# A change to a kernel

A Trainium2 kernel in raw Bass. Each change is traced through the code before it is run; then its result is given, and at the end why.

## The inputs

From the reference program:

~~~python
D_MODEL = 1024
BATCH = 1
SEQ = 512
DEPTH = 2
MIX_WIDTH = D_MODEL
A_HEADS = 4
A_HEAD_DIM = MIX_WIDTH // 2 // A_HEADS
A_WIDTH = A_HEADS * A_HEAD_DIM
B_HEADS = 4
B_HEAD_DIM = MIX_WIDTH // 2 // B_HEADS
B_WIDTH = B_HEADS * B_HEAD_DIM
IN_AB = A_WIDTH + 2 * B_WIDTH
CONV_WIDTH = 31
POOL_WINDOWS = (2, 4, 8, 16)
C_GROUPS = len(POOL_WINDOWS)
C_GROUP_DIM = D_MODEL // C_GROUPS
D_FF = int(math.ceil((8 * D_MODEL / 3) / 256) * 256)
N_EVEN = (DEPTH + 1) // 2
N_ODD = DEPTH // 2
RMS_EPS = 1e-6
LN_EPS = 1e-5
GRID_W = 64
CTX_LEN = 256
N_MIXERS = 2
BLOCK = 128
WINDOW = 128
HEAD_DIM = 64
A_HEADS_2 = D_MODEL // HEAD_DIM
A_KV_HEADS = max(1, A_HEADS_2 // 8)
B_HEADS_2 = D_MODEL // (2 * HEAD_DIM)
D_FF_2 = 4 * D_MODEL
N_MOD = 6
ROPE_BASE = 10000.0
SUBLN_EPS = 1e-5
NEG_INF = -1e30
DEEPNORM_ALPHA = (2 * DEPTH) ** 0.25
DEEPNORM_BETA = (8 * DEPTH) ** -0.25
N_A_LAYERS = (DEPTH + 1) // 2
N_B_LAYERS = DEPTH // 2
_drawn_inputs = setup_inputs
def setup_inputs(seed=0):
    out = dict(first_inputs(seed))
    for name, value in second_inputs(seed + 1).items():
        if name != "x":
            out[name + "_2"] = value
    return out
def setup_inputs(seed=0):
    import zlib
    import numpy as np
    out = dict(_drawn_inputs(seed))
    spreads = {}
    factors = {'conv_b': 3.7,
     'conv_ln_b': 7.282,
     'ctx_2': 3.409,
     'b_ada_2': 3.13,
     'a_wq_2': 5.403,
     'a_wk_2': 5.316,
     'a_sink_2': 8.0,
     'b_lq1_2': 64.0,
     'b_lk1_2': 64.0,
     'b_lq2_2': 8.0,
     'b_lk2_2': 64.0,
     'b_subln_g_2': 8.0}
    for name, (base, spread) in spreads.items():
        noise = np.random.default_rng([zlib.crc32(name.encode()), seed]).standard_normal(out[name].shape)
        drawn = base * np.exp(spread * noise) if base else spread * noise
        out[name] = __import__('jax').numpy.asarray(drawn.astype(out[name].dtype))
    for name, factor in factors.items():
        out[name] = (out[name] * factor).astype(out[name].dtype)
    return out
~~~

## The kernel

This version passes the check below. Parts that the changes do not touch are left out, as marked.

~~~python
import math
from contextlib import ExitStack
import numpy as np
import concourse.bass as bass
import concourse.mybir as mybir
F32 = mybir.dt.float32
F32R = mybir.dt.float32r
BF16 = mybir.dt.bfloat16
ALU = mybir.AluOpType
ACT = mybir.ActivationFunctionType
AX_X = mybir.AxisListType.X
P = 128
D = 1024
KT = D // P
T = 512
C = 256
TT = T + C
# ... lines 18 to 20 left out
QT = T // P
NTT = TT // P
DH = 64
# ... lines 24 to 35 left out
ADA_PAIRS = N_MOD * D // 512
RMS_EPS = 1e-6
LN_EPS = 1e-5
N_SMALL = 2
ALPHA = 4.0 ** 0.25
LAM_INIT = 0.8 - 0.6 * math.exp(-0.3)
SCALE = DH ** -0.5
NEG = -1e30
SUB_SCALE = 2.0 ** -40
SUB_CLAMP = 2.0 ** 40
LAM_CLAMP = 2.0 ** 100
SUB_OVER = 2.0 ** 48
Q_TILES = [*range(QT, NTT), *range(QT)]
# ... lines 49 to 54 stand in the diff
V_HALVES = {0: (0, 1), 1: (2,), 2: (3,), 3: (4,), 4: (5,), 5: (6,), 6: (7,)}
V_COPIES = {0: 2, 2: 3, 4: 4, 6: 5}
QK_BANKS = (2, 3, 4, 5, 0, 1)
TURNED_B = [[], [], [0], [1], [2], [3], [], [4], [5], [6, 7]]
EARLY = 6
NORM_BANK = (7, 2, 3, 7, 4, 5, 6, 7)
X_ONLY = [(0, T)]
X_CTX = [(0, T), (T, C)]
WOUT_BANK = (6, 7, 4, 5, 0, 1, 2, 3)
PF_BANK = (0, 1, 6, 7)
CONV_BANK = 2
GATES_AT = 14
LO_AT = {14: 0, 18: 1, 22: 2, 26: 3}
# ... lines 68 to 122 left out
def build(nc, ins, out):
    ctx = ExitStack()
    with ctx:
# ... lines 126 to 171 left out
        def sem(name):
            name = shared.get(name, (name, 0))[0]
            if name not in sems:
                sems[name] = ctx.enter_context(nc.semaphore(name))
            return sems[name]
        def when(name, count):
            return sem(name), count + shared.get(name, (name, 0))[1]
        def block_used(b):
            return when("w_used", 2 * b + 2)
        def z_ready(engine, bank):
            if bank in (4, 7):
                engine.wait_ge(*when("w_used", 2 * B_POOL + (1 if bank == 4 else 2)))
            else:
                engine.wait_ge(*when("map_done", 1 if bank in (0, 2, 6) else 2 if bank in (1, 3) else 3))
# ... lines 186 to 196 left out
        tmp = sb("tmp", [P, 4, TT])
# ... lines 198 to 222 left out
        sm = sb("sm", [P, 8, 8])
# ... lines 224 to 254 left out
        zhi = nc.alloc_sbuf_tensor_at("zhi", [P, QT, D], F32R, offset=arena_at)
        zlo = nc.alloc_sbuf_tensor_at("zlo", [P, QT, D], F32R, offset=arena_at + 4 * QT * D)
        assert 2 * QT * D <= H_END
        wins, at = carve(HALVES_END, 4, BANDW)
        eye, at = carve(at, BANDW)
        assert at <= HALVES_END + 4 * T
        ending = nc.alloc_sbuf_tensor_at("ending", [P, 2, 4, 2 * P], F32R, offset=arena_at + 4 * HALVES_END)
        arow, at = carve(HALVES_END + 4 * T, 2, 256)
        band = nc.alloc_sbuf_tensor_at("band", [P, 4, BANDW], F32R, offset=arena_at + 4 * at)
        edge = nc.alloc_sbuf_tensor_at("edge", [P, 4, 2, EDGE], F32R, offset=arena_at + 4 * (at + 4 * BANDW))
        icnt, at = carve(at + 4 * BANDW + 8 * EDGE, 4, 2 * EDGE)
        assert at <= ARENA - KT * CSIL - ADA_GROUP - 2
        O, O_END = carve(0, KT, TT)
        cosq, at = carve(HALVES_END, T)
# ... lines 269 to 275 stand in the diff
        ptA0, at = carve(O_END, 5, T)
        assert at <= H_END
        kd, at = carve(base, 2, TT)
        vA, at = carve(at, NTT, P)
        q01 = nc.alloc_sbuf_tensor_at("q01", [P, 2, TT], F32R, offset=arena_at + 4 * H_END)
        q23 = nc.alloc_sbuf_tensor_at("q23", [P, 2, TT], F32R, offset=arena_at + 4 * at)
# ... lines 282 to 287 stand in the diff
        probB2 = [tmp[:, 1, :], tmp[:, 3, :]]
        aT, at = carve(O_END, NTT, T)
        assert at <= H_END
        vB, at = carve(H_END, NTT, 256)
        assert at == HALVES_END
        q0 = nc.alloc_sbuf_tensor_at("q0", [P, KT, TT], F32R, offset=arena_at)
        at = base - 2 * P
        k012 = nc.alloc_sbuf_tensor_at("k012", [P, 3, TT], F32R, offset=arena_at + 4 * at)
        q1 = nc.alloc_sbuf_tensor_at("q1", [P, KT, 256], F32R, offset=arena_at + 4 * (at + 3 * TT))
        assert at + 3 * TT + KT * 256 <= ARENA
        qB = (q0[:, :, T:TT], q1[:, :, :])
        kB = [[k012[:, 0, :], k012[:, 1, :]], [k012[:, 2, :], rstd_r[:, :]]]
        k0_rows, _ = carve(base - 2 * P, 2, TT)
        def square(h):
            if h < 4:
                return X[:, 2 * h:2 * h + 2, T:TT]
            if h < EARLY:
                return k0_rows[:, h - 4, 0:T].rearrange("p (a n) -> p a n", a=2)
            return tmp[:, h - EARLY, 0:T].rearrange("p (a n) -> p a n", a=2)
        def one_of(h):
            return v("lq1", 7 - h, 32)
        def head_columns(early):
            return slice(0, EARLY * QT) if early else slice(EARLY * QT, 8 * QT)
        ps = ctx.enter_context(nc.psum_tensor("ps", [P, 8, 512], F32))
# ... lines 312 to 416 left out
        def _(pool):
# ... lines 418 to 514 left out
            for u in range(N_UNITS):
                pool.wait_ge(*when("denA", u + 1))
                prob = probA[u % 4][:, 1:1 + len(keys(UNITS[u][2])) * P]
                pool.tensor_scalar(prob, prob, sm[:, u % 8, 2:3], 1.0, ALU.mult, ALU.mult).then_inc(sem("pA"), 1)
                if u in TAKE_AT:
# ... lines 520 to 522 left out
                    pool.tensor_scalar(qs[4 * e + h][half], O[half, 4 * g + 2 * e + h // 2, :], 1.0, 1.0, ALU.mult,
                                       ALU.mult).then_inc(sem("qs_hi"), 1)
                    pool.wait_ge(*when("qs_hi", 8 * g + (4 * e + h + 1)))
                if u - 1 in TAKE_AT:
# ... lines 527 to 530 left out
                    pool.tensor_tensor(qs[4 * e + h][other], O[half, 4 * g + 2 * e + h // 2, :], qs[4 * e + h][half],
                                       ALU.subtract).then_inc(sem("qs"), 1)
                    pool.wait_ge(*when("qs", 8 * g + (4 * e + h + 1)))
                if u == KEYS_AT:
                    pool.tensor_scalar(kh[1], kd[:, 1, :], 1.0, 1.0, ALU.mult, ALU.mult).then_inc(sem("ks_hi"), 1)
                if u == KEYS_AT + 1:
                    pool.wait_ge(*when("ks_hi", 2))
                    pool.tensor_tensor(kl[1], kd[:, 1, :], kh[1], ALU.subtract).then_inc(sem("ks"), 1)
# ... lines 539 to 556 left out
            for h in range(EARLY):
# ... lines 558 to 563 left out
                head = O[:, h, 0:T].rearrange("p (a n) -> p a n", a=2)
# ... lines 565 to 575 left out
        def _(pe):
            def product(dst, cols, b, off, rhs, k, kn):
                mm = None
                for w, part in ((whi, 0), (whi, 1), (wlo, 0)):
                    for c, (c0, n) in enumerate(cols):
                        mm = pe.matmul(dst[c], w[:, b % RING, off:off + P], rhs(k, part, c0, n),
                                       start=(k == 0 and w is whi and part == 0), stop=(k == kn - 1 and w is wlo))
# ... lines 583 to 602 left out
            def quarters(bank, cols, src, k):
                n = sum(n for _, n in cols) // 4
                for q in range(4):
                    mm = pe.matmul(ps[32 * q:32 * q + 32, bank, 0:n], ones[:, 0:32], src[:, q * n:(q + 1) * n],
                                   start=(k == 0), stop=(k == KT - 1), skip_group_check=True)
                return mm
            def spread(bank, cols, src):
                n = sum(n for _, n in cols) // 4
                for q in range(4):
                    a, z = q * n, (q + 1) * n
                    for c0, c1 in ((a, z),) if a // 512 == (z - 1) // 512 else ((a, 512), (512, z)):
                        mm = pe.matmul(psf[:, bank * 512 + c0:bank * 512 + c1], ident[:, 32 * q:32 * q + 1].to_broadcast([P, P]),
                                       src[:, c0 - a:c1 - a], start=True, stop=True, skip_group_check=True)
                return mm
            def norm_squares(name, cols):
                for k in range(KT):
                    pe.wait_ge(*when(f"{name}_sq", k + 1))
                    quarters(SQUARES[name], cols, tmp[:, k % 4, :], k).then_inc(sem(f"{name}_sum"), 1)
# ... lines 621 to 684 left out
            def conv_squares(heads):
                for h in heads:
                    pe.wait_ge(*when("csq", h + 1))
                    for q in range(4):
                        mm = pe.matmul(ps[32 * q:32 * q + 32, norm_bank(h), 0:P], ones[:, 0:32], tmp[:, h, q * P:(q + 1) * P],
# ... lines 690 to 698 left out
            def wout(tiles, first, end):
                for j in tiles:
                    b = B_WOUT + j // 2
                    for k in range(first, end):
# ... lines 703 to 707 left out
                        for w, a in ((hi, Ahi), (hi, Alo), (lo, Ahi)):
                            mm = pe.matmul(ps[:, WOUT_BANK[j], :], w[:, at:at + P], a[:, k, 0:T],
                                           start=(k == 0 and w is hi and a is Ahi), stop=(k == KT - 1 and w is lo))
# ... lines 711 to 761 left out
            def ada_rows(name, e, turn, pairs):
                pe.wait_ge(*when(f"{name}_acc", ADA_SUMS * pairs + ADA_SUMS // 2 * (e + 1)))
                for c in range(2):
                    for src in range(2):
                        at = ADA_GROUP * (2 * c + src)
                        mm = pe.matmul(ps[at:at + ADA_GROUP, 6, e * P:(e + 1) * P], one_row[:, 2 - turn:2 - turn + ADA_GROUP],
                                       tmp[:, 2 * e + src, T + c * P:T + (c + 1) * P], start=(turn == 0 and e == 0),
# ... lines 769 to 787 left out
            def swiglu(f, name, ready):
# ... lines 789 to 793 left out
                def down(i, at, slot, more, copies=None):
                    pe.wait_ge(*when(f"{name}_h", 2 * i + 2))
                    for m in range(KT):
                        down_job(name, i, more + SPLITS[at], at, m, h_rhs(slot), X_ONLY, 2)
                        if m == 1 and copies is not None:
# ... lines 799 to 831 left out
            def pool_squares(k):
                pe.wait_ge(*when("n3_sq", k + 1))
                for t in range(QT):
                    mm = pe.matmul(ps[32 * t:32 * t + 32, 7, 0:P], ones[:, 0:32], tmp[:, k % 4, t * P:(t + 1) * P],
# ... lines 836 to 841 left out
            def pool_features(g, tiles):
                for t in tiles:
                    for k in range(2):
                        for a, w in ((Ahi, whi), (Alo, whi), (Ahi, wlo)):
                            at = g // 2 * HALF + k * 512 + g % 2 * 256
                            mm = pe.matmul(psf[:, t * D + g * 256:t * D + (g + 1) * 256], a[:, 2 * g + k, t * P:(t + 1) * P],
                                           w[:, B_POOL % RING, at:at + 256], start=(k == 0 and a is Ahi and w is whi),
                                           stop=(k == 1 and w is wlo), skip_group_check=True)
                return mm
            def pool_windows(j):
                g = j // 2
                for s, first, n, moving in ((1, 0, 2 * P + EDGE, band[:, g, 0:2 * P + EDGE]), (0, 0, 2 * P, ending[:, 0, g, :]),
                                            (2, 2 * P - EDGE, 2 * P + EDGE, band[:, g, P - EDGE:3 * P]),
                                            (3, 2 * P, 2 * P, ending[:, 1, g, :])):
                    for z in (zhi, zlo):
                        mm = pe.matmul(ps[:, Z_TAKEN[j], first:first + n], z[:, s, j * P:(j + 1) * P], moving,
                                       start=(s == 1 and z is zhi), stop=(s == 3 and z is zlo), skip_group_check=True)
# ... lines 859 to 878 left out
            pool_features(2, (3,))
            pool_features(3, (3,)).then_inc(sem("w_used"), 1)
            pe.wait_ge(*when("bands", 46))
            for j in range(KT):
                if j % 4 == 0:
                    pe.wait_ge(*when("z_lo", j + 4))
                pool_windows(j).then_inc(sem("pool_done"), 1)
            norm_squares("n4", X_ONLY)
            swiglu(1, "ff1", "n4_out")
            norm_squares("n5", X_ONLY)
            pe.wait_ge(*when("context_out", 1))
            columns("kvA_done", [(SPLITS[B_KV], B_KV)], X_CTX, [[ps[:, 4, :], ps[:, 5, 0:C]], [ps[:, 6, :], ps[:, 7, 0:C]]], "n5_out")
            pe.wait_ge(*when("w_split", SPLITS[B_KV + 2]))
# ... lines 892 to 898 stand in the diff
                bank = 2 * (j % 4)
                for k in range(KT):
                    if j % 2 == 0 and k % 4 == 0:
                        pe.wait_ge(*when("w_split", SPLITS[b] + k // 4 + 1))
# ... lines 903 to 908 stand in the diff
            query_tile(0)
            pe.wait_ge(*when("kvA_evac", 3))
            for t in range(NTT):
                mm = pe.transpose(psf[:, 4 * 512 + t * P:4 * 512 + (t + 1) * P], vT[:, t * P:(t + 1) * P], ident[:, :])
# ... lines 913 to 919 stand in the diff
                at, ks = scores_at(u, n), keys(n)
                ends = [k for k in (ks[0], ks[-3]) if k != n] if n < QT else []
                high, low = kh[g], kl[g]
                pe.matmul(psf[:, at - 1:at], sink_rows[:, :], sink_parts[:, 8 * g + 4 * e + h:8 * g + 4 * e + h + 1], start=True,
                          stop=True, skip_group_check=True)
                cut = len(ks) * P - C
                def of_keys(part, first, last):
                    if len(ks) == 4:
                        k = part[:, 2 * P:TT] if n else part.rearrange("p (s c) -> p s c", c=C)[:, 0:3:2, :]
                        return pe.matmul(psf[:, at:at + 512], q, k, start=first, stop=last, skip_group_check=True)
                    mm = pe.matmul(psf[:, at + cut:at + cut + C], q, part[:, T:TT], start=first, stop=last, skip_group_check=True)
                    if n < QT:
                        mm = pe.matmul(psf[:, at:at + cut], q, part[:, ks[0] * P:ks[0] * P + cut], start=first, stop=last,
                                       skip_group_check=True)
                    return mm
                of_keys(high, True, False)
                for k in ends:
                    a = at + (k - ks[0]) * P
                    pe.matmul(psf[:, a:a + P], maskb[:, 0, :], maskb[:, 1 if k < n else 2, :], start=False,
                              stop=False, skip_group_check=True)
                return of_keys(low, False, True)
# ... lines 941 to 943 left out
            def window_turn(u):
                ks = keys(UNITS[u][2])
                pe.wait_ge(*when("pA", u + 1))
                pe.wait_ge(*when("ptA", u + 1))
                for t in range(len(ks)):
                    if t == 4:
                        pe.wait_ge(*when("ptA", u + 2))
                    mm = pe.transpose(turned(u, t), probA[u % 4][:, 1 + t * P:1 + (t + 1) * P], ident[:, :])
                mm.then_inc(sem("turnA"), 1)
            def window_values(four, part):
                g, _, n, _ = UNITS[4 * four]
                ks = keys(n)
                if part == 0:
                    pe.wait_ge(*when("ptA", 4 * four + 6))
                    pe.wait_ge(*when("oA", four + 1))
                for t in range(len(ks)):
                    if t // 2 == part:
                        heads = ptA[four % 2][:, t, :].rearrange("p (a h q) -> p h a q", a=2, h=2)
                        for h in range(2):
                            mm = pe.matmul(ps[DH * h:DH * h + DH, 6, 0:2 * P], vA[:, ks[t], DH * g:DH * g + DH], heads[:, h],
# ... lines 964 to 987 stand in the diff
                    window_values(four, part)
            dense("woA", B_WOA, X_CTX, "OA_split")
            pe.wait_ge(*when("woA_evac", 5))
            layernorm("l1", X_CTX, "woA_evac", 0)
            def mlp(l, name, cols, ready):
                B0 = B_ML[l]
                slots = 4 // len(cols)
                dsts = [[ps[:, j * len(cols) + c, 0:n] for c, (_, n) in enumerate(cols)] for j in range(2)]
                def up(i, at, more, ready=None):
                    columns(f"{name}_up", [(more + SPLITS[at], at)], cols, dsts, ready)
                def down(i, at, more, slot):
                    pe.wait_ge(*when(f"{name}_h", 2 * i + 2))
                    for m in range(KT):
# ... lines 1001 to 1051 left out
            def diff_step(st, last):
                key_products(st)
                def values_of(t, half=None):
                    if half != 1:
                        pe.wait_ge(*when("vB", 6 * st + t + 1))
                    for k in range(KT) if half is None else range(4 * half, 4 * half + 4):
                        for a, w in ((Ahi, whi), (Alo, whi), (Ahi, wlo)):
                            mm = pe.matmul(ps[:, 6 + t % 2, 0:256], a[:, k, t * P:(t + 1) * P],
                                           w[:, (B_QKV + 2) % RING, k * 256:(k + 1) * 256],
                                           start=(k == 0 and a is Ahi and w is whi), stop=(k == KT - 1 and w is wlo))
# ... lines 1062 to 1069 left out
                for u in range(10):
# ... lines 1071 to 1090 left out
                    if u == 7 and last:
                        heads_sums(range(EARLY), 7)
                    if u == 8 and last:
                        heads_turned(range(EARLY), 7)
# ... lines 1095 to 1101 left out
            def heads_sums(heads, bank):
                for h in heads:
                    if h < EARLY:
                        pe.wait_ge(*when("oB_early", 3 * h + 3))
                    else:
                        pe.wait_ge(*when("oB_sq", h - EARLY + 1))
                    for t in range(QT):
                        mm = pe.matmul(ps[32 * t:32 * t + 32, bank, 0:P], one_of(h), square(h)[:, t // 2, t % 2 * P:t % 2 * P + P],
                                       start=(h == heads[0]), stop=(h == heads[-1]), skip_group_check=True)
                mm.then_inc(sem("oB_ms"), 1)
            def heads_turned(heads, bank):
                pe.wait_ge(*when("oB_row", 1 if heads[0] == 0 else 2))
                rows = ident[:, :].rearrange("p (t h) -> p h t", t=QT)[:, heads[0]:heads[-1] + 1, :]
                pe.matmul(ps[:, bank, P:P + len(heads) * QT], std[:, 0:P], rows, start=True, stop=True,
# ... lines 1116 to 1127 left out
            for h in range(3, EARLY):
                head_scale(h)
            for k in range(KT):
# ... lines 1131 to 1142 left out
                if k == 1:
                    pe.wait_ge(*when("oB", 9))
                    heads_sums(range(EARLY, 8), 6)
                if k == 2:
                    heads_turned(range(EARLY, 8), 6)
                if k == 4:
                    pe.wait_ge(*when("oB_n", EARLY))
                    pe.wait_ge(*when("oB_r", 4))
                    for h in range(EARLY, 8):
# ... lines 1152 to 1159 left out
        def _(act):
            def copy(dst, src, scale=1.0):
                return act.activation(dst, src, ACT.Copy, scale=scale)
            def norm_squares(name, src, ready, before, each, width):
                act.preload_act_table(ACT.Sqrt)
                for k in range(KT):
# ... lines 1166 to 1171 left out
                    act.activation(tmp[:, k % 4, 0:width], src[:, k, 0:width], ACT.Square).then_inc(sem(f"{name}_sq"), 1)
# ... lines 1173 to 1176 left out
            def split_hi(name, src, ready, each, width):
                for k in range(KT):
                    act.wait_ge(*when(ready, each * (k + 1)))
                    copy(Ahi[:, k, 0:width], src(k)).then_inc(sem(f"{name}_hi"), 1)
            def normed(k):
                return tmp[:, k % 4, 0:T]
# ... lines 1183 to 1187 left out
            def split_hi_modulated(name, use, cols):
                for nth, part in enumerate(PASSES[name]):
                    for k in range(KT):
                        act.wait_ge(*when(f"{name}_m", len(part) * (nth * KT + k + 1)))
                        for c in part:
                            c0, n = cols[c]
                            mm = act.activation(Ahi[:, k, c0:c0 + n], tmp[:, k % 4, c0:c0 + n], ACT.Identity,
                                                bias=s2[:, use, k, c:c + 1])
                        mm.then_inc(sem(f"{name}_hi"), 1)
            def layernorm(name, cols, use):
                width = sum(n for _, n in cols)
                act.wait_ge(*when(f"{name}_part", 1))
                copy(means[:, 0:width // 4], ps[:, PARTS[name], 0:width // 4]).then_inc(sem(f"{name}_parts"), 1)
                norm_squares(name, X, f"{name}_d", 0, len(cols), width)
                norm_std(name, width, 1)
                if use is not None:
# ... lines 1204 to 1213 left out
            for t, j in enumerate((2, 3, 6, 7)):
# ... lines 1215 to 1218 left out
                act.activation(tmp[:, t, 0:T], ps[:, j, :], ACT.Sigmoid).then_inc(sem("sig"), 1)
            act.wait_ge(*when("csm_done", 1))
            for c in range(2):
                copy(csm[:, :, c * P:(c + 1) * P], ps[:, 4 + c, :].rearrange("p (h e) -> p h e", h=HEADS_A)).then_inc(sem("csm"), 1)
            for h in range(HEADS_A):
# ... lines 1224 to 1228 left out
                copy(pf[:, h, :], ps[:, PF_BANK[h], :]).then_inc(sem("pf"), 1)
            def fourier_mid(h):
# ... lines 1231 to 1234 left out
                copy(zz[:, h % 2, :], psf[:, zb:zb + 1024]).then_inc(sem("z"), 1)
            def fourier_out(h):
                act.wait_ge(*when("y_done", h + 1))
                copy(Ahi[:, h, 0:T], ps[:, h % 2, :]).then_inc(sem("mix_hi"), 1)
            def conv_squared(heads):
                for h in heads:
                    act.wait_ge(*when("cd", h + 1))
                    act.activation(tmp[:, h, 0:T], conv[:, h, :], ACT.Square).then_inc(sem("csq"), 1)
# ... lines 1243 to 1247 left out
            def conv_out(heads):
                for h in heads:
                    act.wait_ge(*when("cy", h + 1))
                    act.activation(tmp[:, h, 0:T], conv[:, h, :], ACT.Silu, bias=v("conv_ln_b", h)).then_inc(sem("csilu"), 1)
                for h in heads:
                    act.wait_ge(*when("csilu", h + 1))
                    copy(Ahi[:, 4 + h, 0:T], tmp[:, h, 0:T]).then_inc(sem("mix_hi"), 1)
# ... lines 1255 to 1270 left out
            def swiglu(f, name):
                B0 = B_FF[f]
                def rows(b_a):
                    for e in range(2):
                        if b_a is None:
# ... lines 1276 to 1278 left out
                        copy(arow[:, e, :], ps[:, 6 + e, 0:256]).then_inc(sem(f"{name}_arow"), 1)
                def step(i, b, slot, first, shared_rows=False):
                    for j in range(2):
# ... lines 1282 to 1287 left out
                        act.activation(tmp[:, 2 + j, 0:T], ps[:, j, :], ACT.Silu).then_inc(sem(f"{name}_silu"), 1)
                    if shared_rows:
                        act.wait_ge(*block_used(b + 3))
                        copy(arow[:, 0, :], ps[:, 6, 0:256]).then_inc(sem(f"{name}_arow"), 1)
                    for j in range(2):
                        act.wait_ge(*when(f"{name}_mul", 2 * i + j + 1))
                        copy(hhi[:, slot, j, 0:T], tmp[:, j, 0:T]).then_inc(sem(f"{name}_hi"), 1)
# ... lines 1295 to 1306 left out
            for k in range(KT):
                act.wait_ge(*when("ff0_dfree", 8 * FF_IT + k + 1))
                copy(Ahi[:, k, 0:T], X[:, k, 0:T], v("mix_g", KT + k)).then_inc(sem("n3_hi"), 1)
                if k >= 4:
                    act.wait_ge(*when("n3_sum", k - 3))
                act.activation(tmp[:, k % 4, 0:T], X[:, k, 0:T], ACT.Square).then_inc(sem("n3_sq"), 1)
            act.wait_ge(*when("n3_sum", KT))
            copy(std[:, 0:P], ps[:, 7, 0:P]).then_inc(sem("n3_row"), 1)
            act.wait_ge(*when("n3_col", 1))
            act.activation(sm[:, 0, 0:QT], ps[:, 7, 0:QT], ACT.Sqrt, scale=1.0 / D, bias=epsr[:, 0:1]).then_inc(sem("n3_std"), 1)
            act.wait_ge(*when("n3_rstd", 1))
            for bank in Z_TAKEN:
                z_ready(act, bank)
                copy(zhi[:, bank // 2, bank % 2 * 512:bank % 2 * 512 + 512], ps[:, bank, :],
                     sm[:, 1, bank // 2:bank // 2 + 1]).then_inc(sem("z_hi"), 1)
# ... lines 1322 to 1331 left out
            copy(Ahi[:, :, T:TT], context[:, :, T:TT]).then_inc(sem("context_hi"), 1)
            copy(X[:, :, T:TT], X[:, :, T:TT], ALPHA).then_inc(sem("context_res"), 1)
            rms("n5", "ff1_dfree", 8 * FF_IT, split=False)
            split_hi_modulated("n5", 0, X_ONLY)
            def swap_halves(swap, slot, src, scale):
                for q in range(4):
                    mm = copy(swap[32 * q:32 * q + 32, slot, :], src[32 * (q ^ 1):32 * (q ^ 1) + 32, :], scale)
# ... lines 1339 to 1341 left out
            copy(maskb[:, 0, :], ident[:, :]).then_inc(sem("maskb"), 1)
            copy(maskb[:, 1:3, :], masks).then_inc(sem("maskb"), 1)
            for j in range(2):
# ... lines 1345 to 1348 left out
                bank = 4 + 2 * j
                copy(kd[:, j, T:TT], ps[:, bank + 1, 0:C])
                swap_halves(swapA, j, ps[:, bank, :], 1.0).then_inc(sem("kvA_swap"), 1)
            act.wait_ge(*block_used(B_KV + 1))
            copy(vT[:, 0:T], ps[:, 2, :])
            copy(vT[:, T:TT], ps[:, 3, 0:C]).then_inc(sem("kvA_evac"), 1)
            def take_keys(g):
                act.wait_ge(*when("kvA_evac", 2))
                copy(kh[g], kd[:, g, :]).then_inc(sem("ks_hi"), 1)
            def take_query(g, e, h):
                half = slice(DH * (h % 2), DH * (h % 2) + DH)
                copy(qs[4 * e + h][half], O[half, 4 * g + 2 * e + h // 2, :]).then_inc(sem("qs_hi"), 1)
            act.sem_inc(sem("ptA"), 2)
            act.sem_inc(sem("sA_free"), 2)
            def unit_exp(u):
                n = UNITS[u][2]
                W = len(keys(n)) * P
                a = scores_at(u, n) - 1
                c = sm[:, u % 8, :]
                act.wait_ge(*when("nmA", u + 1))
                act.wait_ge(*when("turnA", u + 1))
                act.activation(probA[u % 4][:, 0:W + 1], psf[:, a:a + W + 1], ACT.Exp, bias=c[:, 0:1],
# ... lines 1371 to 1387 stand in the diff
                if j in (1, 2):
                    act.wait_ge(*when("qA_evac", j))
                    for h in (2 * j - 2, 2 * j - 1):
                        take_query(0, 0, h)
            def take_turned(u):
                n, h = UNITS[u][2:]
                nk = len(keys(n))
                four = (4 + u % 2) * 512
                act.wait_ge(*when("turnA", u + 5))
                act.wait_ge(*when("oA_done", u // 4 + 1))
                if nk > 4:
                    copy(ptA[u // 4 % 2][:, 4, h * P:(h + 1) * P], psf[:, 7 * 512:7 * 512 + P])
# ... lines 1400 to 1411 stand in the diff
                copy(Ahi[:, k, :], O[:, k, :]).then_inc(sem("OA_hi"), 1)
            layernorm("l1", X_CTX, 1)
            def mlp(l, name, cols):
                B0 = B_ML[l]
                width = sum(n for _, n in cols)
                def step(i, b_u, slot, first):
                    for j in range(2):
                        if j:
                            act.wait_ge(*block_used(b_u))
                        else:
                            act.wait_ge(*when(f"{name}_up", i + 1))
                        if not first:
                            act.wait_ge(*when(f"{name}_mul", 2 * i + j - 1))
                        for c, (c0, n) in enumerate(cols):
                            mm = act.activation(tmp[:, 2 + j, c0:c0 + n], ps[:, j * len(cols) + c, 0:n], ACT.Relu)
                        mm.then_inc(sem(f"{name}_relu"), 1)
                    for j in range(2):
                        act.wait_ge(*when(f"{name}_mul", 2 * i + j + 1))
                        copy(hhi[:, slot, j, 0:width], tmp[:, j, 0:width]).then_inc(sem(f"{name}_hi"), 1)
# ... lines 1431 to 1439 left out
            def heads_row(nth):
                act.wait_ge(*when("oB_ms", nth))
                copy(std[:, 0:P], ps[:, 8 - nth, 0:P]).then_inc(sem("oB_row"), 1)
            def diff_step(st, last):
# ... lines 1444 to 1447 left out
                def query_hi(m):
                    act.wait_ge(*when("qkB", 4 * st + m + 3))
                    for t in range(2):
                        q_two = q_turned(m)[DH * t:DH * t + DH].rearrange("p (a n) -> p a n", a=2)
                        for half in range(2):
                            mm = copy(qB[m][DH * half:DH * half + DH, 2 * t:2 * t + 2, :], q_two)
                    mm.then_inc(sem("qkB_hi"), 1)
                def key_hi(m):
# ... lines 1456 to 1460 left out
                    for t in range(2):
                        mm = copy(kB[m][t][DH * t:DH * t + DH], k_turned(m)[DH * t:DH * t + DH])
# ... lines 1463 to 1467 left out
                swapped(ps[:, QK_BANKS[0], :], SCALE, 0)
                act.wait_ge(*block_used(b))
                swapped(ps[:, QK_BANKS[1], :], SCALE, 1)
# ... lines 1471 to 1476 left out
                def take_heads_values(t):
# ... lines 1478 to 1481 left out
                    copy(vB[:, t, :], ps[:, 6 + t % 2, 0:256]).then_inc(sem("vB"), 1)
                for t in range(V_FIRST):
                    take_heads_values(t)
                for u in range(10):
                    if u < 8:
                        act.wait_ge(*when("turnB", 8 * st + u + (2 if u < 2 else 1)))
                        for t in range(2):
                            a = 2 * t * 512 + P
                            c = sm[:, u % 4, :]
# ... lines 1491 to 1499 left out
                    for v_u in TURNED_B[u]:
# ... lines 1501 to 1503 left out
                        copy(aT[:, :, n * P:(n + 1) * P],
# ... lines 1505 to 1512 left out
            def head_hi(h):
                act.wait_ge(*when("oB_n", h + 1))
                copy(Ahi[:, h, 0:T], O[:, h, 0:T]).then_inc(sem("OB_hi"), 1)
# ... lines 1516 to 1518 left out
            for n in range(2):
                act.wait_ge(*when("oB_t", n + 1))
                act.activation(tmp[:, n, 0:T], tmp[:, n, 0:T], ACT.Square).then_inc(sem("oB_sq"), 1)
            heads_row(2)
            for h in range(3, EARLY):
                head_hi(h)
            heads_root(False)
            for h in range(EARLY, 8):
# ... lines 1527 to 1531 left out
        def _(dve):
# ... lines 1533 to 1535 left out
            def norm_rstd(name, width):
                dve.wait_ge(*when(f"{name}_std", 1))
                dve.reciprocal(inv[:, 0:width // 4], roots[:, 0:width // 4]).then_inc(sem(f"{name}_inv"), 1)
# ... lines 1539 to 1542 left out
            def rms(name, g):
                norm_rstd(name, T)
                for k in range(KT + 1):
                    if k < KT:
                        scaled(name, k, g, tmp[:, k % 4, 0:T]).then_inc(sem(f"{name}_y"), 1)
                    if k >= 1:
                        split_lo(f"{name}_out", f"{name}_hi", k - 1, tmp[:, (k - 1) % 4, 0:T], T)
            def modulated(name, nth, k, use, c, c0, n):
                if k >= 4 and c == PASSES[name][nth][0]:
                    dve.wait_ge(*when(f"{name}_out", nth * KT + k - 3))
                dve.scalar_tensor_tensor(out=tmp[:, k % 4, c0:c0 + n], in0=X[:, k, c0:c0 + n], scalar=s1[:, use, k, c:c + 1],
                                         in1=norm_scale(name, c0, n), op0=ALU.mult, op1=ALU.mult).then_inc(sem(f"{name}_m"), 1)
            def split_lo_modulated(name, nth, k, use, cols):
                dve.wait_ge(*when(f"{name}_hi", nth * KT + k + 1))
                for c in PASSES[name][nth]:
                    c0, n = cols[c]
                    mm = dve.scalar_tensor_tensor(out=Alo[:, k, c0:c0 + n], in0=tmp[:, k % 4, c0:c0 + n],
# ... lines 1560 to 1562 left out
            def layernorm(name, cols, use):
# ... lines 1564 to 1571 left out
                if use is not None:
# ... lines 1573 to 1632 left out
            def gated(t):
                dve.wait_ge(*when("sig", t + 1))
                dve.tensor_tensor(upad[:, t, PADC:PADC + T], ps[:, t % 2 + 4 * (t // 2), :], tmp[:, t, 0:T],
# ... lines 1636 to 1655 left out
            def inverse(h):
                dve.wait_ge(*when("cstd", h + 1))
                dve.reciprocal(conv_inv(h), conv_root(h)).then_inc(sem("crstd"), 1)
# ... lines 1659 to 1671 left out
            for tap in range(TAPS):
# ... lines 1673 to 1679 left out
                if tap == LAST_LO_AT:
                    for h in range(2):
                        split_lo("mix_out", "mix_hi", 4 + h, tmp[:, h, 0:T], T)
# ... lines 1683 to 1685 left out
            for h in range(2, 4):
                split_lo("mix_out", "mix_hi", 4 + h, tmp[:, h, 0:T], T)
# ... lines 1688 to 1696 left out
            def swiglu(f, name):
# ... lines 1698 to 1708 left out
                def ada_sums(p, pairs, e, at, after_block):
                    done = ADA_SUMS * pairs + ADA_SUMS // 2 * e
                    for k in range(KT):
# ... lines 1712 to 1715 left out
                        for src in range(2):
# ... lines 1717 to 1723 left out
                            else:
                                dve.wait_ge(*when(f"{name}_acc", done + (2 * k - 2 + src + 1)))
                                to = acc if k < KT - 1 else tmp[:, 2 * e + src, T:TT]
                                mm = dve.scalar_tensor_tensor(out=to, in0=row, scalar=c, in1=acc, op0=ALU.mult, op1=ALU.add)
                            mm.then_inc(sem(f"{name}_acc"), 1)
                def hidden(i, b_u, j, first=False):
# ... lines 1730 to 1736 left out
                    dve.tensor_tensor(tmp[:, j, 0:T], ps[:, 2 + j, :], tmp[:, 2 + j, 0:T], ALU.mult).then_inc(sem(f"{name}_mul"), 1)
                def hidden_lo(i, slot, j):
                    dve.wait_ge(*when(f"{name}_hi", 2 * i + j + 1))
                    dve.tensor_tensor(hlo[:, slot, j, 0:T], tmp[:, j, 0:T], hhi[:, slot, j, 0:T],
# ... lines 1741 to 1748 left out
                def step(i, b, slot, shared_columns=None, last=False):
                    for j in range(2):
                        hidden(i + 1, b + 2, j)
                    for m in range(KT):
# ... lines 1753 to 1755 left out
                        if m == 3 and shared_columns is not None:
# ... lines 1757 to 1786 left out
            dve.reciprocal(sm[:, 1, 0:QT], sm[:, 0, 0:QT]).then_inc(sem("n3_rstd"), 1)
            dve.wait_ge(*when("n3_rstd", 1))
            for n, bank in enumerate(Z_TAKEN):
                at = bank % 2 * 512
                dve.wait_ge(*when("z_hi", n + 1))
                dve.scalar_tensor_tensor(out=zlo[:, bank // 2, at:at + 512], in0=ps[:, bank, :], scalar=sm[:, 1, bank // 2:bank // 2 + 1],
                                         in1=zhi[:, bank // 2, at:at + 512], op0=ALU.mult, op1=ALU.subtract).then_inc(sem("z_lo"), 1)
# ... lines 1794 to 1855 left out
            def rotate(dst, src, scale, half, plain_sem, rot_sem, out_sem):
                dve.scalar_tensor_tensor(out=dst, in0=src, scalar=scale, in1=cosq, op0=ALU.mult,
                                         op1=ALU.mult).then_inc(sem(plain_sem[0]), 1)
                dve.tensor_tensor(half, half, sinq, ALU.mult).then_inc(sem(rot_sem[0]), 1)
                dve.wait_ge(*when(plain_sem[0], plain_sem[1]))
                dve.wait_ge(*when(rot_sem[0], rot_sem[1]))
                dve.tensor_tensor(dst, dst, half, ALU.add).then_inc(sem(out_sem), 1)
            def move(dst, src):
                return dve.tensor_scalar(dst, src, 1.0, None, ALU.mult)
            for j in range(2):
                dve.wait_ge(*when("kvA_swap", j + 1))
                rotate(kd[:, j, 0:T], ps[:, 4 + 2 * j, :], 1.0, swapA[:, j, :], ("kvA_cos", j + 1), ("kvA_sin", j + 1), "kvA_evac")
            dve.wait_ge(*when("vA_done", 1))
            dve.tensor_copy(vA.rearrange("p t d -> p (t d)"), psf[:, 4 * 512:4 * 512 + TT]).then_inc(sem("vA"), 1)
            def take_keys(g):
                dve.wait_ge(*when("ks_hi", g + 1))
                dve.tensor_tensor(kl[g], kd[:, g, :], kh[g], ALU.subtract).then_inc(sem("ks"), 1)
            def take_query(g, e, h):
                half = slice(DH * (h % 2), DH * (h % 2) + DH)
                other = slice(DH - DH * (h % 2), 2 * DH - DH * (h % 2))
                dve.wait_ge(*when("qs_hi", 8 * g + (4 * e + h + 1)))
                dve.tensor_tensor(qs[4 * e + h][other], O[half, 4 * g + 2 * e + h // 2, :], qs[4 * e + h][half],
                                   ALU.subtract).then_inc(sem("qs"), 1)
            def unit_max(u):
                n = UNITS[u][2]
                W = len(keys(n)) * P
# ... lines 1882 to 1892 stand in the diff
                    for h in (2 * j - 2, 2 * j - 1):
                        take_query(0, 0, h)
            dve.wait_ge(*when("vA", 1))
            dve.wait_ge(*when("kvA_evac", 3))
            dve.wait_ge(*when("qA_evac", 8))
            dve.sem_inc(sem("oA"), 1)
            def take_values(four):
                g, e, n, _ = UNITS[4 * four]
# ... lines 1901 to 1914 stand in the diff
            for k in range(KT):
                split_lo("OA_split", "OA_hi", k, O[:, k, :], TT)
            dve.wait_ge(*when("n5_res", KT))
            dve.wait_ge(*when("context_res", 1))
            for j in range(8):
                if j % 2:
                    dve.wait_ge(*block_used(B_WOA + j // 2))
                else:
                    dve.wait_ge(*when("woA_done", j // 2 + 1))
                for c, (c0, n) in enumerate(X_CTX):
                    mm = dve.scalar_tensor_tensor(out=X[:, j, c0:c0 + n], in0=ps[:, 2 * (j % 4) + c, 0:n],
                                                  scalar=mod(0, 2, j, c), in1=X[:, j, c0:c0 + n], op0=ALU.mult, op1=ALU.add)
                mm.then_inc(sem("woA_evac"), 1)
# ... lines 1928 to 1930 left out
            def mlp(l, name, cols):
# ... lines 1932 to 1934 left out
                def hidden(i, j, first=False):
# ... lines 1936 to 1938 left out
                    r = tmp[:, 2 + j, 0:width]
                    dve.tensor_tensor(tmp[:, j, 0:width], r, r, ALU.mult).then_inc(sem(f"{name}_mul"), 1)
                def hidden_lo(i, slot, j):
                    dve.wait_ge(*when(f"{name}_hi", 2 * i + j + 1))
                    dve.tensor_tensor(hlo[:, slot, j, 0:width], tmp[:, j, 0:width], hhi[:, slot, j, 0:width],
# ... lines 1944 to 1984 left out
            def diff_step(st, last):
                def turned(r, bank, scale):
                    dve.wait_ge(*when("swB", 4 * st + r + 1))
                    rotate(ps[:, bank, :], ps[:, bank, :], scale, swapB[:, r % 2, :], ("cosB", 4 * st + r + 1),
# ... lines 1989 to 2004 left out
                turned(0, QK_BANKS[0], SCALE)
                turned(1, QK_BANKS[1], SCALE)
# ... lines 2007 to 2012 left out
                def divisors(u):
                    unit = 8 * st + u
                    c = sm[:, u % 4, :]
                    dve.wait_ge(*when("sB_free", 2 * unit + 4))
                    dve.reciprocal(c[:, 5:6], c[:, 3:4]).then_inc(sem("denB"), 1)
# ... lines 2018 to 2020 left out
                def finish(u):
# ... lines 2022 to 2024 left out
                    dve.scalar_tensor_tensor(out=p0, in0=p1, scalar=sm[:, u % 4, 6:7], in1=p0, op0=ALU.mult,
                                             op1=ALU.add).then_inc(sem("pB"), 1)
                    dve.reciprocal(over0[:, bass.ds(unit, 1)], sm[:, u % 4, 2:3])
                def take_values(hh):
                    head = 2 * st + hh
                    dve.wait_ge(*when("oB_done", head + 2))
                    move(O[:, bass.ds(head, 1), 0:T].rearrange("p a t -> p (a t)"), ps[:, 6, :]).then_inc(sem("oB"), 1)
                for u in range(9):
                    if u >= 1:
                        divisors(u - 1)
                    if u < 8:
                        for t in range(2):
                            a = 2 * t * 512 + P
                            dve.wait_ge(*when("sB", 16 * st + 2 * u + t + 1))
                            dve.tensor_reduce(sm[:, u % 4, t:t + 1], psf[:, a:a + TT], AX_X, ALU.max,
# ... lines 2040 to 2047 left out
            def heads_inverse(early, sums):
# ... lines 2049 to 2059 left out
                dve.reciprocal(roots_h, roots_h).then_inc(sem("oB_r"), 1)
# ... lines 2061 to 2063 left out
            def head_normed(h):
                dve.wait_ge(*when("oB_b", h + 1))
                dve.scalar_tensor_tensor(out=O[:, h, 0:T], in0=O[:, h, 0:T], scalar=lamt[:, 6:7], in1=ps[:, NORM_BANK[h], :],
                                         op0=ALU.mult, op1=ALU.mult).then_inc(sem("oB_n"), 1)
            def head_lo(h):
                split_lo("OB_split", "OB_hi", h, O[:, h, 0:T], T)
            def head_small(n):
                dve.wait_ge(*when("oB", 8 + n))
                dve.wait_ge(*when("turnB", 8 * 3 + 6 + 4))
                dve.tensor_scalar(tmp[:, n, 0:T], O[:, EARLY + n, 0:T], SUB_SCALE, SUB_CLAMP, ALU.mult, ALU.min).then_inc(sem("oB_small"), 1)
                dve.wait_ge(*when("oB_small", n + 1))
                dve.tensor_scalar(tmp[:, n, 0:T], tmp[:, n, 0:T], -SUB_CLAMP, None, ALU.max).then_inc(sem("oB_t"), 1)
            def early_heads():
                heads_inverse(True, ps[:, 7, P:P + EARLY * QT])
# ... lines 2078 to 2092 left out
            heads_inverse(False, ps[:, 6, P:P + (8 - EARLY) * QT])
            for h in range(EARLY, 8):
                head_normed(h)
            for h in range(EARLY, 8):
# ... lines 2097 to 2198 left out
~~~

## The check

Each version is built for the chip and then run in the instruction-level simulator with its race detector on. The run must end, and the outputs must be finite and agree with the reference within bounds. A version can fail by a data race, a semaphore race, a deadlock, NaN or inf, wrong values, a read of memory that it has not written, or a refusal by the build. The simulator fills memory that was never written with NaN and refuses most reads of bytes that still belong to an earlier tile.

## Change 1, to the kernel above

~~~diff
--- before.py
+++ after.py
@@ -49,6 +49,7 @@
 UNITS = [(g, e, n, h) for g in range(2) for e in range(2) for n in Q_TILES for h in range(4)]
 N_UNITS = len(UNITS)
 LEAD = 3
+EARLY = 4
 TAKE_AT = {first + 2 * h: (g, e, h) for first, g, e in ((10, 0, 1), (33, 1, 0), (57, 1, 1)) for h in range(4)}
 KEYS_AT = 28
 V_FIRST = 2
@@ -269,7 +270,6 @@
         sinq, at = carve(at, T)
         masks, base = carve(at, 2, P)
         swapA = halves[:, :, 0:T]
-        swapQ = [tmp[:, 3, 0:T], tmp[:, 0, 0:T]]
         vT = tmp[:, 1, :]
         kh, kl = (std_r[:, :], Alo[:, 0, :]), (rstd_r[:, :], Alo[:, 1, :])
         probA = [tmp[:, i, 0:641] for i in (2, 3, 0, 1)]
@@ -282,6 +282,7 @@
         assert at + 2 * TT <= ARENA
         ptA1 = nc.alloc_sbuf_tensor_at("ptA1", [P, 5, T], F32, offset=Ahi_at)
         ptA = [ptA0, ptA1]
+        swapQ = [tmp[:, 3, 0:T], tmp[:, 0, 0:T]] * 3 + [tmp[:, 1, 0:T], ptA1[:, 4, :]]
         qs = [q23[:, 0, :], q23[:, 1, :], q01[:, 0, :], q01[:, 1, :], *(Ahi[:, 4 + h, :] for h in range(4))]
         swapB = tmp[:, 2:4, 0:T]
         probB = [tmp[:, 0, :], tmp[:, 2, :], std[:, :]]
@@ -892,7 +893,7 @@
             for k in range(KT):
                 mm = product([ps[:, 2, :], ps[:, 3, 0:C]], X_CTX, B_KV + 1, k * 256, a_rhs, k, KT)
             mm.then_inc(sem("w_used"), 2)
-            def query_tile(j):
+            def query_tile(j, between=None):
                 b = B_WQA + j // 2
                 if j >= 4:
                     pe.wait_ge(*when("qA_evac", j - 3))
@@ -903,6 +904,8 @@
                     mm = product([ps[:, bank, :], ps[:, bank + 1, 0:C]], X_CTX, b, k * 256 + j % 2 * P, a_rhs, k, KT)
                     if j % 2 and k % 4 == 3:
                         mm.then_inc(sem("w_used"), 1)
+                    if between is not None and k in (3, 5):
+                        between(k // 2 + 1)
                 if j % 2 == 0:
                     mm.then_inc(sem("qA_done"), 1)
             pe.wait_ge(*when("n5_res", KT))
@@ -913,7 +916,7 @@
             mm.then_inc(sem("vA_done"), 1)
             query_tile(1)
             pe.wait_ge(*when("vA", 1))
-            for j in range(2, 8):
+            for j in range(2, 7):
                 query_tile(j)
             def window_scores(u, g, e, n, h):
                 q = qs[4 * e + h][:, n * P:(n + 1) * P]
@@ -964,24 +967,29 @@
                                            start=(t == 0), stop=(t == len(ks) - 1), skip_group_check=True)
                         if t == len(ks) - 1:
                             mm.then_inc(sem("oA_done"), 1)
+            def unit_scores(u):
+                g, e, n, h = UNITS[u]
+                if n == Q_TILES[0]:
+                    if e == 0 and h == 0:
+                        pe.wait_ge(*when("ks", g + 1))
+                    pe.wait_ge(*when("qs", 8 * g + 4 * e + h + 1))
+                pe.wait_ge(*when("sA_free", u + 1))
+                window_scores(u, g, e, n, h).then_inc(sem("sA"), 1)
             pe.wait_ge(*when("maskb", 2))
             pe.wait_ge(*when("sink", 9))
             pe.sem_inc(sem("turnA"), 4)
             pe.sem_inc(sem("oA_done"), 2)
-            for u in range(N_UNITS + LEAD + 3):
-                if u == 0:
-                    pe.wait_ge(*when("qA_evac", 6))
-                if u == LEAD:
+            pe.wait_ge(*when("qA_evac", 6))
+            unit_scores(0)
+            unit_scores(1)
+            query_tile(7, unit_scores)
+            pe.wait_ge(*when("qA_evac", 7))
+            for u in range(LEAD, N_UNITS + LEAD + 3):
+                if u == LEAD + 4:
                     pe.wait_ge(*when("qA_evac", 8))
-                if u < N_UNITS:
-                    g, e, n, h = UNITS[u]
-                    if n == Q_TILES[0]:
-                        if e == 0 and h == 0:
-                            pe.wait_ge(*when("ks", g + 1))
-                        pe.wait_ge(*when("qs", 8 * g + 4 * e + h + 1))
-                    pe.wait_ge(*when("sA_free", u + 1))
-                    window_scores(u, g, e, n, h).then_inc(sem("sA"), 1)
-                if LEAD <= u < N_UNITS + LEAD:
+                if EARLY <= u < N_UNITS:
+                    unit_scores(u)
+                if u < N_UNITS + LEAD:
                     window_turn(u - LEAD)
                 four, part = divmod(u - LEAD - 4, 4)
                 if four >= 0 and part < 3:
@@ -1371,17 +1379,22 @@
                                accum_out=c[:, 1:2]).then_inc(sem("sA_free"), 1)
             for j in range(8):
                 if j == 7:
-                    unit_exp(0)
+                    for u in range(EARLY):
+                        if u:
+                            act.wait_ge(*when("qA_evac", 4 + u))
+                        unit_exp(u)
                 if j % 2:
                     act.wait_ge(*block_used(B_WQA + j // 2))
                 else:
                     act.wait_ge(*when("qA_done", j // 2 + 1))
                 bank = 2 * (j % 4)
                 copy(O[:, j, T:TT], ps[:, bank + 1, 0:C], SCALE)
-                if j >= 2:
+                if 2 <= j < 6:
                     act.wait_ge(*when("qA_evac", j - 1))
+                if j == 6:
+                    act.wait_ge(*when("vA", 1))
                 for q in range(4):
-                    mm = copy(swapQ[j % 2][32 * q:32 * q + 32], ps[32 * (q ^ 1):32 * (q ^ 1) + 32, bank, :], SCALE)
+                    mm = copy(swapQ[j][32 * q:32 * q + 32], ps[32 * (q ^ 1):32 * (q ^ 1) + 32, bank, :], SCALE)
                 mm.then_inc(sem("qA_swap"), 1)
                 if j == 1:
                     take_keys(0)
@@ -1400,12 +1413,12 @@
                     nk = 4
                 copy(ptA[u // 4 % 2][:, 0:nk, h * P:(h + 1) * P],
                      psf[:, four:four + nk * P].rearrange("p (t q) -> p t q", t=nk)).then_inc(sem("ptA"), 1)
-            for u in range(N_UNITS + LEAD):
-                if u >= LEAD:
-                    take_turned(u - LEAD)
-                if u < N_UNITS:
-                    if u:
-                        unit_exp(u)
+            for u in range(LEAD, N_UNITS + LEAD):
+                if u == LEAD + 4:
+                    act.wait_ge(*when("qA_evac", 8))
+                take_turned(u - LEAD)
+                if EARLY <= u < N_UNITS:
+                    unit_exp(u)
             for k in range(KT):
                 if k == 0:
                     act.wait_ge(*when("oA", 25))
@@ -1882,11 +1895,22 @@
                 a = scores_at(u, n) - 1
                 dve.wait_ge(*when("sA", u + 1))
                 dve.tensor_reduce(sm[:, u % 8, 0:1], psf[:, a:a + W + 1], AX_X, ALU.max, negate=True).then_inc(sem("nmA"), 1)
+            def unit_factor(u):
+                c = sm[:, u % 8, :]
+                dve.wait_ge(*when("sA_free", u + 3))
+                dve.reciprocal(c[:, 2:3], c[:, 1:2]).then_inc(sem("denA"), 1)
             for j in range(8):
+                if j == 6:
+                    unit_max(0)
+                    unit_max(1)
                 if j == 7:
-                    unit_max(0)
+                    for u in range(2, EARLY):
+                        unit_factor(u - 2)
+                        unit_max(u)
+                    for u in range(EARLY - 2, EARLY):
+                        unit_factor(u)
                 dve.wait_ge(*when("qA_swap", j + 1))
-                rotate(O[:, j, 0:T], ps[:, 2 * (j % 4), :], SCALE, swapQ[j % 2], ("qA_cos", j + 1), ("qA_sin", j + 1), "qA_evac")
+                rotate(O[:, j, 0:T], ps[:, 2 * (j % 4), :], SCALE, swapQ[j], ("qA_cos", j + 1), ("qA_sin", j + 1), "qA_evac")
                 if j == 1:
                     take_keys(0)
                 if j in (1, 2):
@@ -1901,14 +1925,11 @@
                 dve.wait_ge(*when("oA_done", four + 3))
                 move(O[:, 4 * g + 2 * e:4 * g + 2 * e + 2, n * P:(n + 1) * P],
                      ps[:, 6, 0:2 * P].rearrange("p (a q) -> p a q", a=2)).then_inc(sem("oA"), 1)
-            for u in range(N_UNITS + LEAD + 4):
+            for u in range(EARLY, N_UNITS + LEAD + 4):
                 if u < N_UNITS:
-                    if u:
-                        unit_max(u)
-                if 1 <= u < N_UNITS + 1:
-                    c = sm[:, (u - 1) % 8, :]
-                    dve.wait_ge(*when("sA_free", u + 2))
-                    dve.reciprocal(c[:, 2:3], c[:, 1:2]).then_inc(sem("denA"), 1)
+                    unit_max(u)
+                if EARLY < u < N_UNITS + 1:
+                    unit_factor(u - 1)
                 four, part = divmod(u - LEAD - 7, 4)
                 if four >= 0 and part == 0:
                     take_values(four)
~~~

### Trace

1. The diff, hunk by hunk.
 - Constants: `EARLY = 4` is added between `LEAD = 3` and `TAKE_AT`.
 - swapQ: the two-entry list goes; an eight-entry list indexed by j appears after `ptA1`. Entries 0 to 5 alternate tmp[3] and tmp[0]; entry 6 is tmp[1]; entry 7 is `ptA1[:, 4, :]`.
 - PE `query_tile`: gains `between`, called at k = 3 and 5.
 - PE: the plain query tiles stop at j = 6.
 - PE: `unit_scores` is factored out; units 0 and 1 are scored, then tile 7 with scores inside it, then a loop from LEAD. Semaphores sA, sA_free, qA_evac, turnA.
 - ACT j loop: `unit_exp` for EARLY units at j == 7, new waits on qA_evac and vA, `swapQ[j]`.
 - ACT unit loop: starts at LEAD, exp only from EARLY.
 - DVE j loop: `unit_factor`, maxima at j == 6 and j == 7, `swapQ[j]`.
 - DVE unit loop: starts at EARLY.

2. Which value does EARLY hold when `build` runs? The new line stands at line 52 of the module, before `TAKE_AT` and `V_FIRST`. Further down, after `TURNED_B`, the unchanged module line is `EARLY = 6`. Both are module-level assignments and the later one wins. `build` reads the global when it is called, so every `EARLY` in it is 6, in the old code (`for h in range(EARLY)`, `EARLY * QT`) and in the new. The differential-attention head code therefore keeps its own value. The new window code gets 6 instead of 4.

3. PE with EARLY = 6. `unit_scores(0)` and `unit_scores(1)` run. `between(k // 2 + 1)` gives 3 // 2 + 1 = 2 at k = 3 and 5 // 2 + 1 = 3 at k = 5. So units 0, 1, 2 and 3 are scored and sA reaches 4. The loop then begins at u = 3 with `if EARLY <= u < N_UNITS`: u = 3, 4, 5 score nothing, and u = 6 scores unit 6. Units 4 and 5 are scored nowhere.

4. Do the first four units get through? PE waits qA_evac 6 before unit 0, which DVE reaches with the rotate of j = 5. Unit 0 needs sA_free 1 and unit 1 needs 2; `act.sem_inc(sem("sA_free"), 2)` gives both. DVE at j == 6 runs `unit_max(0)` and `unit_max(1)`, needing sA 1 and 2, then rotates j = 6, giving qA_evac 7. ACT at j = 6 does not wait for nmA, so its swap comes first without a cycle. Its new wait on vA is met because the value transpose and its DVE copy precede it.

5. ACT at j == 7 now runs `for u in range(EARLY)`, that is 0 to 5. exp(0) writes probA[0], tmp[2]. exp(1) waits qA_evac 5 and writes tmp[3]; the last swap in tmp[3] is j = 4, consumed at evac 5. exp(2) waits 6 and writes tmp[0], last used by j = 5. exp(3) waits 7 and writes tmp[1], which held swap 6. These reuses close by their waits. PE unit 2 needs sA_free 3, given by exp(0); unit 3 needs 4, given by exp(1). Each exp waits turnA u + 1, and `pe.sem_inc(sem("turnA"), 4)` covers u = 0 to 3.

6. ACT at u = 4: `act.wait_ge(*when("qA_evac", 4 + u))` waits for qA_evac 8. The eighth increment is the final add of the DVE rotate for j = 7. That rotate follows `dve.wait_ge(*when("qA_swap", j + 1))` with count 8. The eighth qA_swap is issued by ACT itself after this u loop, in the same j = 7 trip. ACT waits for work that only its own later instructions allow. The wait cannot be met. Could another increment supply it? The printed producers of qA_evac are the eight rotates, one each. Any `shared` offset shifts the wait and the semaphore's history together; the lines defining `shared` are left out, but the printed per-name counts still give only seven.

7. DVE from its side. At j == 7, `for u in range(2, EARLY)` takes 2, 3, 4, 5. u = 2: factor 0 with sA_free 3, then max 2 with sA 3. u = 3: factor 1 with sA_free 4, then max 3 with sA 4. u = 4: factor 2 waits sA_free 5, met by exp(2); max 4 waits sA 5. By step 3 PE has supplied 4. So DVE stands before the rotate of j = 7 too, as a second, independent block.

8. Can PE release DVE by its later sA increment of unit 6? After tile 7 it waits qA_evac 7, which is met. u = 3: `window_turn(0)` waits pA 1 and ptA 1. Pool can give pA 1 after denA 1, and `act.sem_inc(sem("ptA"), 2)` gives the other. u = 4: `window_turn(1)` waits ptA 2, met. u = 5: `window_turn(2)` waits pA 3 and ptA 3. denA 3 was issued by factor 2, so pA 3 comes, but ptA 3 needs `take_turned(0)` on ACT, which stands after the j loop. PE stops there, before u = 6. Even at u = 6, sA_free 7 would be wanted against 2 + 4 = 6. The cycle therefore holds on every schedule.

9. Remaining places before that point: is there an earlier race or a bad read? swapQ[6] is tmp[1], which is also vT. The value transposes read vT, and vA, waited for at j = 6, follows `vA_done`, so the overwrite is ordered. swapQ[7] lies in Ahi at floats 2048 to 2559 of the partition, inside rows 2 and 3 that tile 7 reads. ACT writes it only after `block_used(B_WQA + 3)`, once tile 7's products are finished; it is never reached here.

10. PSUM: tile 6 uses banks 4 and 5, tile 7 banks 6 and 7. `window_turn(0)` and `(1)` use banks near 4 + u % 2 by `take_turned`, after qA_evac 7, so tile 6 is consumed. PE waits qA_evac 6 before the early scores, so banks 0 to 3 are free of tiles 4 and 5. `scores_at` is left out, so the exact score columns are not checked. The sm slots u % 8 for u = 0 to 3 are distinct, so the early maxima and factors do not overlap each other.

11. Weighing: the names match, the operands are legal views, and no race shows in the printed lines before the stop. The constant is rebound to 6, so ACT waits for qA_evac 8 ahead of its own eighth swap, DVE waits for sA 5 with PE held at ptA 3, and none can move. This is certain on every schedule. The forecast is a deadlock.

Verdict before the run: it deadlocks (chance of passing: 2 in 100).

### Result

The version deadlocked.

~~~text
DeadlockException: Deadlock detected!
simulate(): machine quiescent with 31 timeline(s) still parked — deadlock:
  core 0 I-11679: parked on SemWait { wait: SyncWait { sync_type: semaphore, id: 178, ant_name: Some("qA_evac"), wait_mode: sem_ge_imm, wait_value: Some(8), wait_reg: None }, receive_overhead_ns: 4 }
  core 0 I-1529: parked on SemWait { wait: SyncWait { sync_type: semaphore, id: 123, ant_name: Some("denA"), wait_mode: sem_ge_imm, wait_value: Some(4), wait_reg: None }, receive_overhead_ns: 35 }
  core 0 I-15403: parked on SemWait { wait: SyncWait { sync_type: semaphore, id: 184, ant_name: Some("sA"), wait_mode: sem_ge_imm, wait_value: Some(5), wait_reg: None }, receive_overhead_ns: 7 }
[cut]
~~~

## Trying a fix

Steps 2, 6 and 7 found this fault: the later `EARLY = 6` leaves qA_evac parked at 8, sA at 5 and denA at 4, factor 3 never being reached. A repair must give every window use a separate name worth 4; the differential heads still need 6.

~~~diff
--- before.py
+++ after.py
@@ -50,5 +50,5 @@
 N_UNITS = len(UNITS)
 LEAD = 3
-EARLY = 4
+UNITS_EARLY = 4
 TAKE_AT = {first + 2 * h: (g, e, h) for first, g, e in ((10, 0, 1), (33, 1, 0), (57, 1, 1)) for h in range(4)}
 KEYS_AT = 28
@@ -988,5 +988,5 @@
                 if u == LEAD + 4:
                     pe.wait_ge(*when("qA_evac", 8))
-                if EARLY <= u < N_UNITS:
+                if UNITS_EARLY <= u < N_UNITS:
                     unit_scores(u)
                 if u < N_UNITS + LEAD:
@@ -1380,5 +1380,5 @@
             for j in range(8):
                 if j == 7:
-                    for u in range(EARLY):
+                    for u in range(UNITS_EARLY):
                         if u:
                             act.wait_ge(*when("qA_evac", 4 + u))
@@ -1418,5 +1418,5 @@
                     act.wait_ge(*when("qA_evac", 8))
                 take_turned(u - LEAD)
-                if EARLY <= u < N_UNITS:
+                if UNITS_EARLY <= u < N_UNITS:
                     unit_exp(u)
             for k in range(KT):
@@ -1905,8 +1905,8 @@
                     unit_max(1)
                 if j == 7:
-                    for u in range(2, EARLY):
+                    for u in range(2, UNITS_EARLY):
                         unit_factor(u - 2)
                         unit_max(u)
-                    for u in range(EARLY - 2, EARLY):
+                    for u in range(UNITS_EARLY - 2, UNITS_EARLY):
                         unit_factor(u)
                 dve.wait_ge(*when("qA_swap", j + 1))
@@ -1926,8 +1926,8 @@
                 move(O[:, 4 * g + 2 * e:4 * g + 2 * e + 2, n * P:(n + 1) * P],
                      ps[:, 6, 0:2 * P].rearrange("p (a q) -> p a q", a=2)).then_inc(sem("oA"), 1)
-            for u in range(EARLY, N_UNITS + LEAD + 4):
+            for u in range(UNITS_EARLY, N_UNITS + LEAD + 4):
                 if u < N_UNITS:
                     unit_max(u)
-                if EARLY < u < N_UNITS + 1:
+                if UNITS_EARLY < u < N_UNITS + 1:
                     unit_factor(u - 1)
                 four, part = divmod(u - LEAD - 7, 4)
~~~

With 4, ACT waits for at most qA_evac 7 before its last swap, which the rotate of j = 6 supplies. DVE asks for sA 4 and sA_free 6, both supplied, and PE resumes at unit 4 without a gap. The new risk is a race the deadlock hid, in the reused tmp[1], the Ahi slice or the score columns of the left-out `scores_at`. The printed waits order the first two, so a pass is likely. Chance of passing: 88 in 100.

The patched version passed the check.

The run confirms that the eight renamed uses, taken together, end the deadlock in the simulator; the patched version was not run on a chip. No use was tested alone. The patch cures the fault: the window code gets 4 and the differential heads keep 6. It adds no wait and gives up no part of the change. The race feared around the left-out `scores_at` did not show. The printed window code holds no other use of `EARLY` to mend.

## Why change 1 failed

The deciding rule is Python's: a function looks up a module global when it runs, so the last module-level assignment holds in all of `build`. Before the change the printed module assigned `EARLY` once, and the window code did not read it: its loops started at unit 0 and treated only that unit apart. A chip would hang as well, since no increment can satisfy the waits; the Trainium skill's page on debugging hangs names unsatisfiable semaphore waits as a cause.

The trace in hindsight. Step 2 decided it, by finding the later `EARLY = 6`; steps 3, 6 and 7 turned it into waits, and their counts hold. PE's stop at `ptA` 3 in step 8 is not among the printed waits, so it is likely but not shown. Step 7's second block goes with the first: in the patched version DVE asks for no more than `sA` 4 before its last rotate. Step 6 leaned on the left-out `shared`; the printed wait for `qA_evac` at 8 settles that doubt. Step 10 leaned on the left-out `scores_at`; the patched version, with four early units, passed the race detector, which settles that doubt for the simulator only.

To carry over. When a change adds a module-level constant, search the whole module for another assignment of that name, take the last one as the value inside functions, and recount every loop and wait with it.
